# A change to a kernel

A Trainium2 kernel in raw Bass. Each change is traced through the code before it is run; then its result is given, and at the end why.

## The inputs

From the reference program:

~~~python
D_MODEL = 1024
BATCH = 1
SEQ = 1024
DEPTH = 1
DEC_BATCH = 8
DEC_SEQ = 1
PAST_LEN = 8192
PAGE_SIZE = 128
MIX_WIDTH = D_MODEL
SB_WIDTH = MIX_WIDTH // 2
SSM_WIDTH = MIX_WIDTH - SB_WIDTH
SB_HEAD_DIM = 64
SB_HEADS = SB_WIDTH // SB_HEAD_DIM
SB_BIAS_INIT = -8.0
SSM_GROUP = 16
SSM_GROUPS = SSM_WIDTH // SSM_GROUP
SSM_STATE = 64
D_FF = 2816
N_MEM = 256
X_HEADS = 4
X_HEAD_DIM = D_MODEL // X_HEADS
Q_BLOCK = 128
EPS = 1e-6
DT_MIN = 0.001
DT_MAX = 0.1
A_RE_CLIP = -1e-4
kernel_name = 'hymba_stickbreak_s5_macaron_step'
F32 = jnp.float32
~~~

The reference program's inputs, by name, type and shape:

~~~text
x_prompt: float32 [1, 1024, 1024]
x_sample: float32 [8, 1, 1024]
cache_k: float32 [1, 640, 128, 8, 64]
cache_v: float32 [1, 640, 128, 8, 64]
state_ssm_re: float32 [1, 8, 32, 64]
state_ssm_im: float32 [1, 8, 32, 64]
cache_mem_k: float32 [1, 8, 256, 4, 256]
cache_mem_v: float32 [1, 8, 256, 4, 256]
page_table: int32 [8, 64]
mem_prompt: float32 [1, 256, 1024]
g_ffn1: float32 [1, 1024]
w_ffn1_gate: float32 [1, 1024, 2816]
w_ffn1_up: float32 [1, 1024, 2816]
w_ffn1_down: float32 [1, 2816, 1024]
g_mix: float32 [1, 1024]
w_in: float32 [1, 1024, 2048]
sb_bias: float32 [1, 8]
ssm_a_re: float32 [1, 32, 64]
ssm_a_im: float32 [1, 32, 64]
ssm_log_dt: float32 [1, 32]
ssm_b_re: float32 [1, 32, 64, 16]
ssm_b_im: float32 [1, 32, 64, 16]
ssm_c_re: float32 [1, 32, 16, 64]
ssm_c_im: float32 [1, 32, 16, 64]
ssm_d: float32 [1, 512]
w_glu: float32 [1, 512, 512]
b_glu: float32 [1, 512]
g_sb_out: float32 [1, 512]
g_ssm_out: float32 [1, 512]
w_out: float32 [1, 1024, 1024]
g_xattn: float32 [1, 1024]
g_mem: float32 [1, 1024]
w_xq: float32 [1, 1024, 1024]
w_xk: float32 [1, 1024, 1024]
w_xv: float32 [1, 1024, 1024]
w_xo: float32 [1, 1024, 1024]
g_ffn2: float32 [1, 1024]
w_ffn2_gate: float32 [1, 1024, 2816]
w_ffn2_up: float32 [1, 1024, 2816]
w_ffn2_down: float32 [1, 2816, 1024]
g_final: float32 [1024]
~~~

## The kernel

This version passes the check below. Parts that the changes do not touch are left out, as marked.

~~~python
import math
from contextlib import ExitStack
import concourse.bass as bass
from concourse import mybir
from concourse.alu_op_type import AluOpType as ALU
F32 = mybir.dt.float32
F32R = mybir.dt.float32r
I32 = mybir.dt.int32
ACT = mybir.ActivationFunctionType
AX = mybir.AxisListType
ds = bass.ds
P = 128
EPS = 1e-6
KD = 8
NP = 1024
NS = 8
NT = NP + NS
D = 1024
FF = 2816
# ... lines 20 to 22 left out
ALL_TILES = [(0, 344), (344, 344), (688, 344)]
# ... lines 24 to 26 left out
class Stream:
# ... lines 28 to 40 left out
    def load(self, eng, n, c, src, shape=None):
# ... lines 42 to 49 left out
    def next_stage(self, sp, count, stage):
# ... lines 51 to 53 left out
    def hi(self, act, n, c, turn, free=None, used=None):
# ... lines 55 to 59 left out
    def lo(self, dve, n, c):
# ... lines 61 to 63 left out
    def ready(self, pe, n):
# ... lines 65 to 80 left out
class Late:
    def __init__(self, k, name, tiles, src, gain, hi, lo, square=None, acc=None, root=None, mean=None, banks=(), blocks=KD,
                 first=1):
        self.k, self.tiles, self.src, self.gain, self.blocks, self.first_sums = k, tiles, src, gain, blocks, first
        self.has_root = root is not None
        self.hi_, self.lo_, self.square_, self.acc, self.root, self.mean_, self.banks = hi, lo, square, acc, root, mean, banks
        self.hi_done, self.lo_done, self.squared, self.added, self.summed, self.averaged, self.rooted, self.inverse = (
            k.sem(f"{name}_{s}") for s in ("hi_done", "lo_done", "squared", "added", "summed", "averaged", "rooted", "inverse"))
    def at(self, m):
        t, k = divmod(m, self.blocks)
        return (t, k) + tuple(self.tiles[t])
    def count(self):
        return len(self.tiles) * self.blocks
    def hi(self, act, m):
        t, k, t0, n = self.at(m)
        act.activation(self.hi_[:, k, t0:t0 + n], self.src(k, t0, n), ACT.Copy, scale=self.gain(k)).then_inc(self.hi_done, 1)
    def lo(self, v, m):
        t, k, t0, n = self.at(m)
# ... lines 99 to 101 left out
    def operand(self, pe, t, k):
        pe.wait_ge(self.lo_done, t * self.blocks + k + 1)
    def squares(self, act, t):
        t0, n = self.tiles[t]
        act.activation(self.acc[:, t, 0:n], self.src(0, t0, n), ACT.Square).then_inc(self.squared, 1)
        ring = self.square_.shape[1]
        for k in range(1, self.blocks):
            j = t * (self.blocks - 1) + k - 1
            if j >= ring:
                act.wait_ge(self.added, j - ring + 1)
            act.activation(self.square_[:, j % ring, 0:n], self.src(k, t0, n), ACT.Square).then_inc(self.squared, 1)
# ... lines 113 to 121 left out
    def sums(self, pe, t):
# ... lines 123 to 129 left out
        t0, n = self.tiles[t]
# ... lines 131 to 135 left out
    def invert(self, v, t):
        t0, n = self.tiles[t]
        r, x = self.root[:, t0:t0 + n], self.acc[:, t, 0:n]
        v.wait_ge(self.rooted, t + 1)
        v.scalar_tensor_tensor(out=x, in0=r, scalar=-0.5, in1=r, op0=ALU.mult, op1=ALU.mult).then_inc(self.inverse, 1)
        v.wait_ge(self.inverse, 3 * t + 1)
        v.tensor_tensor(x, x, self.mean_[:, t, 0:n], ALU.mult).then_inc(self.inverse, 1)
        v.wait_ge(self.inverse, 3 * t + 2)
        v.scalar_tensor_tensor(out=r, in0=x, scalar=1.5, in1=r, op0=ALU.add, op1=ALU.mult).then_inc(self.inverse, 1)
        v.wait_ge(self.inverse, 3 * t + 3)
    def inverse_rms(self, t):
        t0, n = self.tiles[t]
        return self.root[:, t0:t0 + n]
class Final:
    GROUPS = [(0, 2, P), (2, 3, P), (5, 3, P), (8, 1, NS)]
# ... lines 151 to 155 left out
        self.k, self.tiles, self.acc, self.square = k, tiles, acc, square
# ... lines 157 to 159 left out
        self.mean, self.root, self.step = (k.at(f"y_{n}", [P, 9]) for n in ("mean", "root", "step"))
# ... lines 161 to 167 left out
        t0, n = self.tiles[t]
# ... lines 169 to 172 left out
    def gain_of(self, act, m):
        t, k = divmod(m, KD)
        t0, n = self.tiles[t]
        act.activation(self.scaled[:, k, t0:t0 + n], self.k.xT[:, k, t0:t0 + n], ACT.Copy,
                       scale=self.k.gains[:, 5, k:k + 1]).then_inc(self.gained, 1)
# ... lines 178 to 186 left out
    def sums(self, pe, g):
# ... lines 188 to 200 left out
    def invert(self, v, g):
        b, m, p = self.GROUPS[g]
        r, y, x = self.root[0:p, b:b + m], self.mean[0:p, b:b + m], self.step[0:p, b:b + m]
        v.wait_ge(self.rooted, g + 1)
        v.scalar_tensor_tensor(out=x, in0=r, scalar=-0.5, in1=r, op0=ALU.mult, op1=ALU.mult).then_inc(self.inverse, 1)
        v.wait_ge(self.inverse, 3 * g + 1)
        v.tensor_tensor(x, x, y, ALU.mult).then_inc(self.inverse, 1)
        v.wait_ge(self.inverse, 3 * g + 2)
        v.scalar_tensor_tensor(out=r, in0=x, scalar=1.5, in1=r, op0=ALU.add, op1=ALU.mult).then_inc(self.inverse, 1)
        v.wait_ge(self.inverse, 3 * g + 3)
# ... lines 211 to 240 left out
    def act(self, act):
        self.roots(act, 0)
        self.roots(act, 1)
        for b in range(9):
            self.out_by_act(act, b)
            if b == 3:
                self.roots(act, 2)
                self.roots(act, 3)
    def dve(self, v):
        self.invert(v, 0)
        self.invert(v, 1)
        for b in range(9):
            self.out_by_dve(v, b)
            if b == 3:
                self.invert(v, 2)
                self.invert(v, 3)
# ... lines 257 to 264 left out
class Project:
    def __init__(self, k, name, count, src, hi, lo, tiles, banks, blocks=KD, late=None, more=(), operand=None):
        self.k, self.count, self.src, self.hi_, self.lo_, self.late, self.operand = k, count, src, hi, lo, late, operand
        self.tiles, self.banks, self.blocks = tiles, banks, blocks
        self.w = Stream(k, name, blocks * P, more)
        self.summed = k.sem(f"{name}_summed")
        self.drained = k.sem(f"{name}_drained")
# ... lines 272 to 286 left out
    def act(self, act, drain=None, ahead=True, beside=None):
        T = len(self.tiles)
        def hi(n, c, turn):
# ... lines 290 to 304 left out
        at = (0, 6, 12) if self.late.count() > 15 else (0, 3, 6)
        return at.index(m) if m in at else None
    def act_ahead(self, act):
        if not self.late:
            for n in range(3):
                self.w.hi(act, n, n, n // 2 + 1)
            return
        for m in range(self.late.count()):
            if (n := self.weight_at(m)) is not None:
                self.w.hi(act, n, n, n // 2 + 1)
            self.late.hi(act, m)
        if self.late.has_root:
            for t in range(len(self.tiles)):
                self.late.squares(act, t)
            for t in range(len(self.tiles)):
                self.late.roots(act, t)
    def dve_ahead(self, v):
        if not self.late:
            for n in range(3):
                self.w.lo(v, n, n)
            return
        self.w.lo(v, 0, 0)
        later = {self.late.count() - 4: 1, self.late.count() - 1: 2}
        for m in range(self.late.count()):
            self.late.lo(v, m)
            if m in later:
                self.w.lo(v, later[m], later[m])
        if self.late.has_root:
            for t in range(len(self.tiles)):
                self.late.adds(v, t)
    def dve(self, v, drain=None, ahead=True, beside=None):
        T = len(self.tiles)
# ... lines 337 to 350 left out
    def pe(self, pe, beside=None):
        T = len(self.tiles)
# ... lines 353 to 386 left out
        b, at = divmod(t, self.PERIOD)
# ... lines 388 to 396 left out
        b, at = divmod(t - self.VALUES - (self.PERIOD - 1), self.PERIOD)
# ... lines 398 to 438 left out
        self.sums = k.sem(f"{name}_sums")
# ... lines 440 to 596 left out
        at = lambda name, shape, kb: k.nc.alloc_sbuf_tensor_at(name, shape, F32, offset=k.x_offset + kb * 1024)
# ... lines 598 to 634 left out
        self.tables_in, self.consts, self.biased, self.kept, self.softplus_done, self.sums, self.later, self.within, self.logw, self.done = (
            k.sem(f"lastw_{s}") for s in ("tables_in", "consts", "biased", "kept", "softplus", "sums", "later", "within", "logw", "done"))
# ... lines 637 to 667 left out
    def act(self, act):
        act.wait_ge(self.biased, 1)
        act.preload_act_table_set("natural_log_exp_and_others")
        act.activation(self.e[:, :], self.zb[:, :], ACT.Abs).then_inc(self.kept, 1)
        act.wait_ge(self.kept, 1)
        act.activation(self.e[:, :], self.e[:, :], ACT.Exp, scale=-1.0).then_inc(self.kept, 1)
        act.wait_ge(self.kept, 2)
        act.activation(self.e[:, :], self.e[:, :], ACT.Ln, bias=1.0).then_inc(self.kept, 1)
        act.wait_ge(self.logw, 2)
        act.activation(self.w, self.zb[:, :], ACT.Exp).then_inc(self.done, 1)
# ... lines 678 to 749 left out
class Kernel:
# ... lines 751 to 753 left out
        self.cursor = (nc.sbuf_base + 31) // 32 * 32
        self.persistent()
    def sem(self, name):
        return self.nc.alloc_semaphore(name=name)
    def at(self, name, shape, dt=F32):
        size = 4
        for n in shape[1:]:
            size *= n
        t = self.nc.alloc_sbuf_tensor_at(name, shape, dt, offset=self.cursor)
        self.cursor += (size + 31) // 32 * 32
        return t
# ... lines 765 to 767 left out
        self.xT = self.at("xT", [P, KD, NT])
# ... lines 769 to 774 left out
        self.ones = self.at("ones", [P, P])
        self.gains = self.at("gains", [P, 7, KD])
        self.b_glu = self.at("b_glu", [P, 4])
        self.osT = self.at("osT", [P, 4, NS])
        self.psum = self.ctx.enter_context(nc.psum_tensor("banks", [P, 8 * 512], F32))
        self.ps = [self.psum[:, b * 512:(b + 1) * 512] for b in range(8)]
        self.arena = self.cursor
# ... lines 782 to 810 left out
    def samples_ahead(self):
        nc, a, o, ps, place = self.nc, self.a, self.o, self.ps, self.place
        CH, RING, NFF, FB = 256, 5, FF // 256, FF // P
        T, L, C, G = 16, 8, 16, 32
# ... lines 815 to 831 left out
        mean, inv, fix = (place(f"a_{n}", [P, 8], 141 + i / 32) for i, n in enumerate(("mean", "inv", "fix")))
# ... lines 833 to 836 left out
        proj = place("a_proj", [NS, 2048], 24, ring=True)
# ... lines 838 to 875 left out
        at = {item: n for n, item in enumerate(order)}
# ... lines 877 to 889 left out
        with nc.Block() as block:
# ... lines 891 to 948 left out
            def _(act):
# ... lines 950 to 970 left out
                def silu(c):
# ... lines 972 to 974 left out
                def squares(tb):
                    act.wait_ge(xp_in[tb % 4], 16 * (tb // 4 + 1))
                    for h in range(2):
                        m = 2 * tb + h
                        if m:
                            act.wait_ge(q["p_squared"], m)
                        act.activation(unused[:, :], xp[:, tb % 4, h * 512:(h + 1) * 512], ACT.Square,
                                       accum_out=ss[:, tb, h:h + 1]).then_inc(q["p_squared"], 1)
# ... lines 983 to 1018 left out
                def hi(m):
# ... lines 1020 to 1235 left out
            def _(pe):
# ... lines 1237 to 1242 left out
                def sums(j):
# ... lines 1244 to 1358 left out
    def ffn1(self):
        nc, a, ps = self.nc, self.a, self.ps
        self.cursor = self.arena
        name, tiles, gate, up, down = "ffn", PROMPT_TILES, a["w_ffn1_gate"], a["w_ffn1_up"], a["w_ffn1_down"]
        T, N, GROUPS, DOWNS, DR = 2, NP, FF // 256, 2 * KD, 2
# ... lines 1364 to 1377 left out
        silu = self.sem(f"{name}_silu")
        g_done = self.sem(f"{name}_g_done")
        g_hi = self.sem(f"{name}_g_hi")
        g_lo = self.sem(f"{name}_g_lo")
        down_ps = self.sem(f"{name}_down_ps")
        drained = self.sem(f"{name}_drained")
# ... lines 1384 to 1405 left out
        with nc.Block() as block:
            @block.sync
            def _(sp):
                def load(n):
                    if n < len(units):
                        src, parts = weight_unit(n)
# ... lines 1412 to 1436 left out
            def _(act):
# ... lines 1438 to 1440 left out
                def hi(n):
# ... lines 1442 to 1450 left out
                def beside(t):
                    if (b := plan.sample(t, plan.KEEP)) is not None:
                        d.log_keep(act, b)
                    if (b := plan.sample(t, plan.WEIGH)) is not None:
                        d.weights(act, b)
                    if (b := plan.weighed(t, plan.STORE)) is not None:
                        d.store(act, b)
# ... lines 1458 to 1476 left out
            def _(v):
# ... lines 1478 to 1491 left out
                def beside(t):
                    if (b := plan.sample(t, plan.SOFT)) is not None:
                        d.softplus(v, b)
                    if (b := plan.sample(t, plan.LATER)) is not None:
                        d.later_pages(v, b)
                    if (b := plan.sample(t, plan.LOGW)) is not None:
                        d.log_weights(v, b)
                    if (b := plan.weighed(t, plan.OWN)) is not None:
                        d.own_heads(v, b)
# ... lines 1501 to 1542 left out
            def _(pe):
# ... lines 1544 to 1560 left out
                def down_tile(i, m):
# ... lines 1562 to 1566 left out
                    if k == 0:
                        pe.wait_ge(g_lo, i * (2 * T) + (2 * T + t + 1))
                    before = [x for x in range(m) if DOWN[x] == DOWN[m]]
                    if before:
                        pe.wait_ge(drained, i * DOWNS + before[-1] + 1)
                    elif DOWN[m] in GATE:
                        units_of_gate = min(2 * i + 3, 2 * GROUPS)
                        pe.wait_ge(silu, units_of_gate * T + DOWN[m] - GATE[0] + 1)
                    elif DOWN[m] in UP:
                        pe.wait_ge(g_done, i * (2 * T) + (T + DOWN[m] - UP[0] + 1 + T))
                    elif i:
                        pe.wait_ge(drained, (i - 1) * DOWNS + last_down(DOWN[m]) + 1)
# ... lines 1579 to 1583 left out
                def beside(t):
                    for n in plan.quads(t):
                        d.weigh(pe, n)
                    if (b := plan.weighed(t, plan.COLUMNS)) is not None:
                        d.columns(pe, b)
                    if (b := plan.sample(t, plan.SUMS)) is not None:
                        d.page_sums(pe, b)
                    if (b := plan.sample(t, plan.TRI)) is not None:
                        d.within_page(pe, b)
                unit_tile("gate", 0, 0, 0)
                unit_tile("gate", 0, 0, 1)
                for t in ticks:
# ... lines 1596 to 1598 left out
                    elif at < 8:
                        if i + 1 < GROUPS:
                            unit_tile("gate", i + 1, 0, at - 6)
                    else:
                        for m in range(4 * (at - 8), 4 * (at - 7)):
                            down_tile(i, m)
# ... lines 1605 to 1646 stand in the diff
        SLOT = [[X, Y, Z, Y, X, Z, Y], [X, Z, Y, Z, X, Y, Z]]
        cols = lambda x, half: x[:, half * H:(half + 1) * H].rearrange("p (a n) -> p a n", a=2)
        quarter = lambda t, f, half: cols(t[:, f], half)
        rms = lambda half: cols(root, half)
        def half_slot(t, n):
            return t[n % 6 // 2][:, n % 2 * 512:n % 2 * 512 + 512]
# ... lines 1653 to 1666 left out
        is_first = lambda i: isinstance(i, int) and i == 0
        x = self.xT
        g = lambda k: self.gains[:, gain, k:k + 1]
        with self.nc.Block() as block:
            @block.sync
            def _(sp):
                def pair(i, turn, unit, parts):
                    sp.wait_ge(raw_free, i * 3 + turn)
# ... lines 1675 to 1684 left out
            def _(act):
                def split(i, ph, o):
                    if SUM_FOR[o]:
                        act.wait_ge(s_sum, i * SUMS + 4 * ph + SUM_FOR[o])
# ... lines 1689 to 1694 left out
                    elif ph == 0 and o in (0, 1):
                        if not is_first(i):
                            act.wait_ge(product_ps, i * OPS - (1 if o == 0 else 0))
                    else:
                        act.wait_ge(product_ps, i * OPS + (7 * ph + o - 5))
                    act.activation(half_slot(self.whi, 7 * ph + o), SOURCE[o], ACT.Copy).then_inc(w_hi, 1)
                def split_down(i, f):
                    for r in range(2):
                        act.wait_ge(landed[r], i * 48 + 48)
                    act.wait_ge(product_ps, i * OPS + (10, 12)[f])
                    act.activation(self.whi[1 + f][:, :], raw[f], ACT.Copy).then_inc(w_hi, 1)
                def copy_first(i, ph):
                    if ph:
                        act.wait_ge(combined, i * COMBOS + 5)
                    elif not is_first(i):
                        act.wait_ge(combined, i * COMBOS - (COMBOS - 17))
                    act.wait_ge(product_ps, i * OPS + 7 * ph + 1)
                    act.activation(u1[:, :, :], X, ACT.Copy).then_inc(u_copied, 1)
                def silu_of(i, n):
                    f, half = FS[n]
                    act.wait_ge(combined, i * COMBOS + (4, 6, 9, 11)[n])
                    act.activation(quarter(glo_f, f, half), quarter(glo_f, f, half), ACT.Silu).then_inc(silu, 1)
                def hi_of(i, n):
# ... lines 1718 to 1765 stand in the diff
                            split(i, 0, o)
                        copy_first(i, 0)
                        split(i, 0, 6)
                    split(i, 1, 0)
                    split(i, 1, 1)
                    silu_of(i, 0)
                    split(i, 1, 2)
                    silu_of(i, 1)
                    split(i, 1, 3)
                    silu_of(i, 2)
                    split(i, 1, 4)
# ... lines 1777 to 1789 left out
                    else:
                        for m in range(TILES_DOWN):
                            act.wait_ge(added, i * TILES_DOWN + (m + 1))
# ... lines 1793 to 1797 left out
            def _(v):
                def low(i, ph, o):
                    n = 7 * ph + o
                    v.wait_ge(w_hi, i * LOS + (n + 1))
                    ins = v.tensor_tensor(half_slot(self.wlo, n), SOURCE[o], half_slot(self.whi, n).bitcast(F32), ALU.subtract)
                    ins.then_inc(w_lo, 1)
                def low_down(i, f):
                    v.wait_ge(w_hi, i * LOS + 15 + f)
                    v.tensor_tensor(self.wlo[1 + f][:, :], raw[f], self.whi[1 + f][:, :].bitcast(F32), ALU.subtract).then_inc(w_lo, 1)
                def free_raw(i, n):
                    v.wait_ge(w_lo, i * LOS + n)
                    v.sem_inc(raw_free, 1)
# ... lines 1810 to 1818 left out
                def sum4(i, ph):
                    v.wait_ge(s_sum, i * SUMS + 4 * ph + 3)
                    v.tensor_tensor(a12, a12, a11, ALU.subtract).then_inc(s_sum, 1)
# ... lines 1822 to 1831 left out
                def part(i, ph, j):
                    v.wait_ge(product_ps, i * OPS + (7 * ph + j + 1))
                def second(i, ph, base):
                    v.wait_ge(u_copied, i * 2 + ph + 1)
                    part(i, ph, 1)
                    combine(i, base, u2[:, :, :], u1[:, :, :], SLOT[ph][1])
                def third(i, ph, base):
                    part(i, ph, 2)
                    combine(i, base, u3[:, :, :], u2[:, :, :], SLOT[ph][2], done=base - 1)
                def weighted(i, ph, n, t, f, half, base):
                    combine(i, base, quarter(t, f, half), quarter(t, f, half), rms(half), ALU.mult, done=base - 1)
                    if ph:
                        v.wait_ge(silu, i * 4 + n + 1)
# ... lines 1845 to 1866 left out
                def lo_of(i, n):
                    f, half = FS[n]
                    v.wait_ge(g_hi, i * 4 + n + 1)
                    v.tensor_tensor(quarter(glo, f, half), quarter(glo_f, f, half), quarter(ghi, f, half).bitcast(F32), ALU.subtract).then_inc(g_lo, 1)
                def drain(i, m):
                    t, k = divmod(m, KD)
                    t0, n = tiles[t]
                    y = x[:, k, t0:t0 + n]
# ... lines 1875 to 1931 stand in the diff
                    low(i, 1, 2)
                    c22(i, 0, 7)
                    low(i, 1, 3)
                    c12(i, 0, 10)
                    low(i, 1, 4)
                    low(i, 1, 5)
                    sum4(i, 1)
                    low(i, 1, 6)
                    free_raw(i, 14)
                    second(i, 1, 12)
                    third(i, 1, 13)
                    c21(i, 1, 14)
                    low_down(i, 0)
                    c11(i, 1, 17)
# ... lines 1946 to 1953 stand in the diff
                    for m in range(TILES_DOWN):
                        drain(i, m)
                        if m == 5 and not last:
                            begin(i + 1, 0)
                        if last and m:
# ... lines 1959 to 1963 left out
            def _(pe):
                def product(i, ph, j, free=None, count=0):
                    n = 7 * ph + j
                    start = is_first(i) and ph == 0
                    pe.wait_ge(w_lo, i * LOS + (n + 1))
                    if free is not None:
# ... lines 1970 to 1977 stand in the diff
                                                k == 0, k == KH - 1)
                    last.then_inc(product_ps, 1)
                def square_sums(t):
# ... lines 1981 to 2004 stand in the diff
                    product(i, 1, 0, combined, i * COMBOS + 5)
                    product(i, 1, 1, combined, i * COMBOS + 8)
                    product(i, 1, 2, combined, i * COMBOS + 10)
                    product(i, 1, 3, combined, i * COMBOS + 12)
                    product(i, 1, 4, u_copied, i * 2 + 2)
                    product(i, 1, 5, combined, i * COMBOS + 13)
                    product(i, 1, 6, combined, i * COMBOS + 14)
                    pe.wait_ge(w_lo, i * LOS + 16)
                    for m in range(TILES_DOWN):
                        t, k = divmod(m, KD)
                        t0, n = tiles[t]
                        if k == 0:
                            pe.wait_ge(g_lo, i * 4 + (2 if t == 0 else 4))
                        earlier = [y for y in range(m) if DOWN[y] == DOWN[m]]
                        if earlier:
                            pe.wait_ge(added, i * TILES_DOWN + (earlier[-1] + 1))
                        elif DOWN[m] in (2, 3):
                            pe.wait_ge(combined, i * COMBOS + 21)
                        elif DOWN[m] in (4, 5):
                            pe.wait_ge(combined, i * COMBOS + 24)
                        elif first:
                            pe.wait_ge(late.averaged, T)
                        else:
                            pe.wait_ge(added, i * TILES_DOWN)
# ... lines 2029 to 2035 left out
    def project_in(self):
        nc, a = self.nc, self.a
        self.cursor = self.arena
# ... lines 2039 to 2042 left out
        self.cursor = self.after_qkvu - 4 * 4096
        square, acc, mean = (self.at(f"in_{n}", [P, 2, 512]) for n in ("square", "acc", "mean"))
        root = self.place("in_root", [P, NP], 128)
        late = Late(self, "in_n", PROMPT_TILES, lambda k, t0, n: self.xT[:, k, t0:t0 + n],
                    lambda k: self.gains[:, 1, k:k + 1], hhi, hlo, square, acc, root, mean, [6, 7])
        proj = Project(self, "in", 16, lambda n, c, half: a["w_in"].rearrange("(k p) n -> p k n", p=P)[:, :, ds(n * P, P)],
                       hhi, hlo, PROMPT_TILES, [0, 1, 2, 3, 4, 5], late=late)
        self.last = last = LastKeys(self, self.place("last_q", [P, 512], 132), self.place("last_pages", [1, 64], 134, I32))
        with nc.Block() as block:
# ... lines 2052 to 2065 left out
            def _(v):
# ... lines 2067 to 2071 left out
                def beside(n):
                    for chunk in last.chunks(n):
                        last.score(v, chunk)
# ... lines 2075 to 2078 left out
    def attention(self):
        nc, a, o, ps = self.nc, self.a, self.o, self.ps
        self.cursor = self.after_qkvu
# ... lines 2082 to 2106 left out
        items = []
# ... lines 2108 to 2274 left out
        nc, a, o, ps = self.nc, self.a, self.o, self.ps
        T, L, C, G = 16, 8, 16, 32
        XW, SW = P + 40, P + 1
        place = self.place
# ... lines 2279 to 2593 left out
    def place(self, name, shape, kb, dt=F32, ring=False):
        off = (self.ring_start if ring else self.arena) + int(kb * 1024) // 32 * 32
        size = 4
        for n in shape[1:]:
            size *= n
        assert off + size <= (self.ring_end if ring else self.nc.sbuf_usable_end), name
        return self.nc.alloc_sbuf_tensor_at(name, shape, dt, offset=off)
    def memory(self):
        nc, a, o, ps = self.nc, self.a, self.o, self.ps
        NM = 256
        place = self.place
# ... lines 2605 to 2612 left out
        late = Late(self, "m_n", [(0, NM)], lambda k, t0, n: mT[:, k, t0:t0 + n], lambda k: self.gains[:, 3, k:k + 1], hhi, hlo,
                    place("m_square", [P, 2, NM], 81), place("m_acc", [P, 1, NM], 83), place("m_root", [P, NM], 84),
                    place("m_mean", [P, 1, NM], 85), [4], first=0)
        square = place("mn_square", [P, 8, 344], 109)
# ... lines 2617 to 2624 left out
        proj = Project(self, "m", 16, lambda n, c, half: view(("w_xk", "w_xv")[c % 2])[:, :, ds(half * P, P)],
# ... lines 2626 to 2628 left out
        with nc.Block() as block:
# ... lines 2630 to 2638 left out
            def _(act):
# ... lines 2640 to 2644 left out
                def beside(n):
                    if n in (1, 2, 3, 4):
                        i, t = NORMS[n - 1]
                        if i == 0:
                            act.wait_ge(joined, 1)
                        halves[i].squares(act, t)
                    if n in (5, 6, 7, 8):
                        i, t = NORMS[n - 5]
                        halves[i].roots(act, t)
# ... lines 2654 to 2659 left out
            def _(v):
                proj.credits_dve(v)
                proj.credits_drain(v)
                v.wait_ge(mT_sb, 4)
                def drain(n, c, t, t0, size, bank):
                    dst = (self.mkT, mvT)[n % 2]
                    v.tensor_tensor(dst[:, n // 2, :], ps[bank][:, 0:size], late.inverse_rms(0), ALU.mult).then_inc(proj.drained, 1)
                def beside(n):
                    if n in (2, 3, 4, 5):
                        i, t = NORMS[n - 2]
                        halves[i].adds(v, t)
                    if n in (7, 8, 9, 10):
                        i, t = NORMS[n - 7]
                        half = halves[i]
                        half.invert(v, t)
                        t0, size = half.tiles[t]
                        for k in range(4):
                            x = half.src(k, t0, size)
                            v.tensor_tensor(x, x, half.inverse_rms(t), ALU.mult).then_inc(mixed, 1)
                proj.dve(v, drain, beside=beside)
            @block.tensor
            def _(pe):
# ... lines 2682 to 2688 left out
                def beside(n):
                    if n in (5, 6, 7, 8):
                        i, t = NORMS[n - 5]
                        halves[i].sums(pe, t)
                proj.pe(pe, beside)
                pe.wait_ge(proj.drained, 16 + 3)
                pe.wait_ge(halves[1].averaged, 3)
                for i in range(8):
                    j, b, half = i // 4, i // 2 % 2, i % 2
                    if i >= 4:
                        pe.wait_ge(out_sb, i - 3)
                    for m in range(4):
# ... lines 2701 to 2710 stand in the diff
                proj.sp(sp)
                proj.w.next_stage(sp, KD, next_stage)
                if after:
# ... lines 2714 to 2720 stand in the diff
                proj.credits_drain(v)
# ... lines 2722 to 2728 stand in the diff
    def mix(self):
        place = self.place
        hi = place("mix_hi", [P, KD, NT], 0, F32R)
        lo = place("mix_lo", [P, KD, NT], 81, F32R)
        late = Late(self, "mix_n", ALL_TILES, lambda k, t0, n: (self.oT, self.ossm)[k // 4][:, k % 4, t0:t0 + n],
                    lambda k: self.gains[:, 6, k:k + 1], hi, lo)
        self.add_product("mix", "w_out", hi, lo, "xq", late, lambda sp: sp.wait_ge(self.memory_stored, 32))
    def cross_queries(self):
        nc, a, place = self.nc, self.a, self.place
        self.xhi = place("x_hi", [P, KD, NT], 0, F32R)
        self.xlo = place("x_lo", [P, KD, NT], 64.5, F32R)
        self.qT = place("x_qT", [P, KD, NT], 97)
        root = place("x_root", [P, NT], 129.5)
        acc = place("x_acc", [P, 3, 344], 133.75)
        mean = place("x_mean", [P, 3, 344], 33)
        square = place("x_square", [P, 2, 344], 37.25)
        late = Late(self, "x_n", ALL_TILES, lambda k, t0, n: self.xT[:, k, t0:t0 + n],
                    lambda k: self.gains[:, 2, k:k + 1], self.xhi, self.xlo, square, acc, root, mean, [6, 7])
        proj = Project(self, "xq", KD, lambda n, c, half: a["w_xq"].rearrange("(k p) n -> p k n", p=P)[:, :, ds(n * P, P)],
                       self.xhi, self.xlo, ALL_TILES, [0, 1, 2, 3, 4, 5], late=late)
        with nc.Block() as block:
# ... lines 2750 to 2756 left out
            def _(v):
                proj.credits_dve(v)
                proj.credits_drain(v)
                def drain(n, c, t, t0, size, bank):
                    v.tensor_tensor(self.qT[:, n, t0:t0 + size], self.ps[bank][:, 0:size], late.inverse_rms(t),
                                    ALU.mult).then_inc(proj.drained, 1)
                proj.dve(v, drain)
# ... lines 2764 to 2766 left out
    def cross(self):
        nc, a, ps, place = self.nc, self.a, self.ps, self.place
# ... lines 2769 to 2774 left out
        sums = place("c_sums", [P, 2, 4], 44.8)
# ... lines 2776 to 2794 left out
        with nc.Block() as block:
# ... lines 2796 to 2927 left out
            def _(pe):
# ... lines 2929 to 2973 left out
                for first in (0, 4):
                    pe.wait_ge(q["padded"], first + 4)
                    for c in range(4):
                        pe.wait_ge(v_in[first + c], 16)
                    for k in range(2):
                        for half in range(2):
                            for c in range(4):
                                b = first + c
                                ins = pe.matmul(ps[2 + half][32 * c:32 * c + 32, :], pad[:, b, k], values[b][:, k, half * 512:(half + 1) * 512],
                                                start=first == 0 and k == 0, stop=first == 4 and k == 1)
# ... lines 2984 to 2987 left out
                ins.then_inc(q["columns"], 1)
def build(nc, a, o):
    k = Kernel(nc, a, o)
    with k.ctx:
        for phase in (
# ... lines 2993 to 2999 stand in the diff
_INS = ["x_prompt", "x_sample", "cache_k", "cache_v", "state_ssm_re", "state_ssm_im", "cache_mem_k", "cache_mem_v",
        "page_table", "mem_prompt", "g_ffn1", "w_ffn1_gate", "w_ffn1_up", "w_ffn1_down", "g_mix", "w_in", "sb_bias",
        "ssm_a_re", "ssm_a_im", "ssm_log_dt", "ssm_b_re", "ssm_b_im", "ssm_c_re", "ssm_c_im", "ssm_d", "w_glu",
        "b_glu", "g_sb_out", "g_ssm_out", "w_out", "g_xattn", "g_mem", "w_xq", "w_xk", "w_xv", "w_xo", "g_ffn2",
        "w_ffn2_gate", "w_ffn2_up", "w_ffn2_down", "g_final"]
# ... lines 3005 to 3027 left out
    for name, shape, _ in _OUTS:
# ... lines 3029 to 3032 left out
~~~

## The check

Each version is built for the chip and then run in the instruction-level simulator with its race detector on. The run must end, and the outputs must be finite and agree with the reference within bounds. A version can fail by a data race, a semaphore race, a deadlock, NaN or inf, wrong values, a read of memory that it has not written, or a refusal by the build. The simulator fills memory that was never written with NaN and refuses most reads of bytes that still belong to an earlier tile.

## Change 1, to the kernel above

~~~diff
--- before.py
+++ after.py
@@ -1605,42 +1605,102 @@
                     beside(t)
                 for t in range(plan.TICKS, plan.TICKS + plan.PERIOD):
                     beside(t)
+    def seven_operands(self, name):
+        H, KH = NT // 2, KD // 2
+        block = KH * H * 4 / 1024
+        where = {"b11": (4, 5), "t2": (6, 7), "t3": (0, 1), "t4": (2, 12), "b21": (3, 8), "t1": (9, 13), "b22": (10, 11)}
+        hi = [self.place(f"{name}_{x}_hi", [P, KH, H], block * h, F32R) for x, (h, _) in where.items()]
+        lo = [self.place(f"{name}_{x}_lo", [P, KH, H], block * l, F32R) for x, (_, l) in where.items()]
+        sums = {x: self.place(f"{name}_{x}", [P, KH, H], block * (16 if x == "t3" else l)) for x, (_, l) in where.items()}
+        return hi, lo, [sums[x] for x in where], self.place(f"{name}_acc", [P, 3, 344], 14 * block)
+    def seven_ahead(self, proj, gain):
+        tiles = ALL_TILES
+        H, KH = NT // 2, KD // 2
+        B11, T2, T3, T4, _, T1, _ = range(7)
+        hi, lo, total, acc = self.seven_operands("xo_next")
+        b12 = self.place("xo_next_b12", [P, KH, H], 15 * KH * H * 4 / 1024)
+        square = self.place("xo_next_square", [P, 2, 344], 14 * KH * H * 4 / 1024 + 4.03125)
+        b11_hi, b11_lo, b12_in, t1_sum, t2_sum, t2_hi, t2_lo, t3_sum, t4_sum, squared, added = (self.sem(f"xo_next_{n}") for n in (
+            "b11_hi", "b11_lo", "b12_in", "t1_sum", "t2_sum", "t2_hi", "t2_lo", "t3_sum", "t4_sum", "squared", "added"))
+        x = self.xT
+        g = lambda k: self.gains[:, gain, k:k + 1]
+        def act(eng):
+            def beside(n):
+                for t, (t0, size) in enumerate(tiles):
+                    eng.wait_ge(proj.drained, len(proj.banks) + 3 * n + t + 1)
+                    j = 3 * (n - 1) + t
+                    if j >= 2:
+                        eng.wait_ge(added, j - 1)
+                    eng.activation(square[:, j % 2, 0:size] if n else acc[:, t, 0:size], x[:, n, t0:t0 + size], ACT.Square).then_inc(squared, 1)
+                k = n % KH
+                if n < KH:
+                    eng.activation(hi[B11][:, k], x[:, k, 0:H], ACT.Copy, scale=g(k)).then_inc(b11_hi, 1)
+                    eng.activation(b12[:, k], x[:, k, H:NT], ACT.Copy, scale=g(k)).then_inc(b12_in, 1)
+                else:
+                    eng.wait_ge(t2_sum, k + 1)
+                    eng.activation(hi[T2][:, k], total[T2][:, k], ACT.Copy).then_inc(t2_hi, 1)
+            return beside
+        def dve(v):
+            def beside(n):
+                k = n % KH
+                if n >= KH:
+                    v.wait_ge(proj.drained, len(proj.banks) + 3 * n + 3)
+                    v.scalar_tensor_tensor(out=total[T2][:, k], in0=x[:, n, H:NT], scalar=g(n), in1=total[T1][:, k], op0=ALU.mult,
+                                           op1=ALU.add).then_inc(t2_sum, 1)
+                    v.scalar_tensor_tensor(out=total[T3][:, k], in0=x[:, n, H:NT], scalar=g(n), in1=b12[:, k], op0=ALU.mult,
+                                           op1=ALU.subtract).then_inc(t3_sum, 1)
+                    v.wait_ge(t2_sum, k + 1)
+                    v.scalar_tensor_tensor(out=total[T4][:, k], in0=x[:, n, 0:H], scalar=g(n), in1=total[T2][:, k], op0=ALU.mult,
+                                           op1=ALU.subtract).then_inc(t4_sum, 1)
+                    v.wait_ge(t2_hi, k + 1)
+                    v.wait_ge(t4_sum, k + 1)
+                    v.tensor_tensor(lo[T2][:, k], total[T2][:, k], hi[T2][:, k].bitcast(F32), ALU.subtract).then_inc(t2_lo, 1)
+                for t, (t0, size) in enumerate(tiles):
+                    j = 3 * (n - 1) + t
+                    if n:
+                        v.wait_ge(squared, 3 * n + t + 1)
+                        if n > 1:
+                            v.wait_ge(added, j - 2)
+                        v.tensor_tensor(acc[:, t, 0:size], acc[:, t, 0:size], square[:, j % 2, 0:size], ALU.add).then_inc(added, 1)
+                if n < KH:
+                    v.wait_ge(b11_hi, k + 1)
+                    v.scalar_tensor_tensor(out=lo[B11][:, k], in0=x[:, k, 0:H], scalar=g(k), in1=hi[B11][:, k].bitcast(F32), op0=ALU.mult,
+                                           op1=ALU.subtract).then_inc(b11_lo, 1)
+                    v.wait_ge(b12_in, k + 1)
+                    v.scalar_tensor_tensor(out=total[T1][:, k], in0=x[:, k, 0:H], scalar=g(k), in1=b12[:, k], op0=ALU.mult,
+                                           op1=ALU.subtract).then_inc(t1_sum, 1)
+            return beside
+        return act, dve
     def ffn_by_seven(self, name, gate, up, down, gain):
         a, ps = self.a, self.ps
-        self.cursor = self.arena
         tiles = ALL_TILES
         T, N = len(tiles), NT
         GROUPS = FF // 256
         TILES_DOWN = KD * T
         H, S, KH = NT // 2, NT // 4, KD // 2
         OPS, LOS, COMBOS = 14, 16, 26
-        names = ("b11", "t2", "t3", "t4", "b21", "t1", "b22")
-        bhi = [self.at(f"{name}_{x}_hi", [P, KH, H], F32R) for x in names]
-        blo = [self.at(f"{name}_{x}_lo", [P, KH, H], F32R) for x in names]
         B11, T2, T3, T4, B21, T1, B22 = range(7)
+        bhi, blo, total, acc = self.seven_operands(name)
+        arena_off = 14 * KH * H * 4 / 1024
+        self.cursor = self.arena + 14 * KH * H * 4
         ghi = self.at(f"{name}_ghi", [P, 2, N], F32R)
         glo = self.at(f"{name}_glo", [P, 2, N], F32R)
-        arena_off = 14 * KH * H * 4 / 1024
-        blo_f = [self.place(f"{name}_{x}", [P, KH, H], (7 + j) * KH * H * 4 / 1024) for j, x in enumerate(names)]
         ghi_f = self.place(f"{name}_g_temp", [P, 2, N], arena_off)
         glo_f = self.place(f"{name}_g", [P, 2, N], arena_off + 8.0625)
-        acc = self.place(f"{name}_acc", [P, T, 344], arena_off)
         mean = self.place(f"{name}_mean", [P, T, 344], arena_off + 4.03125)
-        b12 = self.place(f"{name}_b12", [P, KH, H], arena_off + 8.0625)
         root = self.at(f"{name}_root", [P, N])
         u1 = self.at(f"{name}_u1", [P, 2, S])
         u2 = self.at(f"{name}_u2", [P, 2, S])
         u3 = self.at(f"{name}_u3", [P, 2, S])
         s1 = self.at(f"{name}_s1", [P, KH * P])
-        square = acc
         y_acc = self.place(f"{name}_y_acc", [P, T, 344], 70)
         y_square = self.place(f"{name}_y_square", [P, 2, 344], 75)
-        late = Late(self, f"{name}_n", tiles, None, None, None, None, square, acc, root, mean, [6, 7, 6])
+        late = Late(self, f"{name}_n", tiles, None, None, None, None, None, acc, root, mean, [6, 7])
         final = Final(self, tiles, y_acc, y_square)
         landed = self.landed_ahead["ffn2"]
-        b_hi, b12_in, b_sum, b_lo, squared, square_used, raw_free, s_sum, w_hi, w_lo, product_ps, u_copied, combined, silu, g_hi, g_lo, \
+        b_hi, b_lo, raw_free, s_sum, w_hi, w_lo, product_ps, u_copied, combined, silu, g_hi, g_lo, \
             down_ps, added = (self.sem(f"{name}_{s}") for s in (
-                "b_hi", "b12_in", "b_sum", "b_lo", "squared", "square_used", "raw_free", "s_sum", "w_hi", "w_lo", "product_ps", "u_copied",
+                "b_hi", "b_lo", "raw_free", "s_sum", "w_hi", "w_lo", "product_ps", "u_copied",
                 "combined", "silu", "g_hi", "g_lo", "down_ps", "added"))
         DOWN = 3 * [6, 7, 2, 3, 4, 5] + 3 * [6, 7]
         X, Y, Z = (self.psum[:, b * 512:(b + 2) * 512].rearrange("p (a n) -> p a n", a=2)[:, :, 0:S] for b in (0, 2, 4))
@@ -1718,48 +1778,33 @@
                     f, half = FS[n]
                     act.wait_ge(combined, i * COMBOS + (16, 19, 23, 26)[n])
                     act.activation(quarter(ghi, f, half), quarter(glo_f, f, half), ACT.Copy).then_inc(g_hi, 1)
-                def squares(t):
-                    t0, n = tiles[t]
-                    for k in range(KD):
-                        j = t * KD + k
-                        if j >= 2:
-                            act.wait_ge(square_used, j - 1)
-                        act.activation(square[:, j % 2, 0:n], x[:, k, t0:t0 + n], ACT.Square).then_inc(squared, 1)
                 def mean_of(t):
                     n = tiles[t][1]
                     act.wait_ge(late.summed, t + 1)
                     act.activation(mean[:, t, 0:n], ps[(6, 7, 6)[t]][:, 0:n], ACT.Copy, scale=1.0 / D, bias=EPS).then_inc(late.averaged, 1)
-                def operand(b, src, ready):
+                def operand(b, src, scale=lambda k: 1.0):
                     for k in range(KH):
-                        if ready is not None:
-                            act.wait_ge(b_sum, ready + k + 1)
-                        act.activation(bhi[b][:, k], src(k)[0], ACT.Copy, scale=src(k)[1]).then_inc(b_hi, 1)
+                        act.activation(bhi[b][:, k], src(k), ACT.Copy, scale=scale(k)).then_inc(b_hi, 1)
                 split(0, 0, 0)
-                operand(B11, lambda k: (x[:, k, 0:H], g(k)), None)
-                for k in range(KH):
-                    act.activation(b12[:, k], x[:, k, H:N], ACT.Copy, scale=g(k)).then_inc(b12_in, 1)
                 split(0, 0, 1)
-                operand(T2, lambda k: (blo_f[T2][:, k], 1.0), 4)
+                operand(T3, lambda k: total[T3][:, k])
                 split(0, 0, 2)
-                operand(T3, lambda k: (blo_f[T3][:, k], 1.0), 12)
+                operand(T4, lambda k: total[T4][:, k])
+                mean_of(0)
                 split(0, 0, 3)
-                operand(T4, lambda k: (blo_f[T4][:, k], 1.0), 8)
-                squares(0)
-                operand(B21, lambda k: (x[:, KH + k, 0:H], g(KH + k)), None)
-                operand(T1, lambda k: (blo_f[T1][:, k], 1.0), 0)
-                operand(B22, lambda k: (x[:, KH + k, H:N], g(KH + k)), None)
+                act.wait_ge(b_lo, KH)
+                copy_first(0, 0)
+                operand(B21, lambda k: x[:, KH + k, 0:H], lambda k: g(KH + k))
                 split(0, 0, 4)
-                split(0, 0, 5)
-                copy_first(0, 0)
-                split(0, 0, 6)
-                squares(1)
-                mean_of(0)
-                squares(2)
                 mean_of(1)
                 mean_of(2)
                 for t, (t0, n) in enumerate(tiles):
                     act.wait_ge(late.averaged, t + 1)
                     act.activation(root[:, t0:t0 + n], mean[:, t, 0:n], ACT.Abs_reciprocal_sqrt).then_inc(late.rooted, 1)
+                operand(T1, lambda k: total[T1][:, k])
+                split(0, 0, 5)
+                split(0, 0, 6)
+                operand(B22, lambda k: x[:, KH + k, H:N], lambda k: g(KH + k))
                 def body(i, last):
                     if not is_first(i):
                         for o in (2, 3, 4, 5):
@@ -1875,57 +1920,46 @@
                     v.wait_ge(down_ps, i * TILES_DOWN + (m + 1))
                     v.scalar_tensor_tensor(out=y, in0=ps[DOWN[m]][:, 0:n], scalar=0.5, in1=y, op0=ALU.mult,
                                            op1=ALU.add).then_inc(added, 1)
-                def operand_sum(b, k, src, kd, in1, op):
-                    v.scalar_tensor_tensor(out=blo_f[b][:, k], in0=src, scalar=g(kd), in1=in1, op0=ALU.mult,
-                                           op1=op).then_inc(b_sum, 1)
-                def operand_lo(b, hi_count):
+                def operand_lo(b, j, blocks=range(KH)):
+                    for k in blocks:
+                        v.wait_ge(b_hi, KH * j + k + 1)
+                        v.tensor_tensor(blo[b][:, k], total[b][:, k], bhi[b][:, k].bitcast(F32), ALU.subtract).then_inc(b_lo, 1)
+                def scaled_lo(b, j, c0):
                     for k in range(KH):
-                        v.wait_ge(b_hi, hi_count + k + 1)
-                        v.tensor_tensor(blo[b][:, k], blo_f[b][:, k], bhi[b][:, k].bitcast(F32), ALU.subtract).then_inc(b_lo, 1)
-                def scaled_lo(b, hi_count, k0, c0):
-                    for k in range(KH):
-                        v.wait_ge(b_hi, hi_count + k + 1)
-                        v.scalar_tensor_tensor(out=blo[b][:, k], in0=x[:, k0 + k, c0:c0 + H], scalar=g(k0 + k), in1=bhi[b][:, k].bitcast(F32),
+                        v.wait_ge(b_hi, KH * j + k + 1)
+                        v.scalar_tensor_tensor(out=blo[b][:, k], in0=x[:, KH + k, c0:c0 + H], scalar=g(KH + k), in1=bhi[b][:, k].bitcast(F32),
                                                op0=ALU.mult, op1=ALU.subtract).then_inc(b_lo, 1)
                 sum1(0, 0)
                 low(0, 0, 0)
                 sum3(0, 0)
                 sum2(0, 0)
-                scaled_lo(B11, 0, 0, 0)
-                for k in range(KH):
-                    v.wait_ge(b12_in, k + 1)
-                    operand_sum(T1, k, x[:, k, 0:H], k, b12[:, k], ALU.subtract)
-                for k in range(KH):
-                    v.wait_ge(b_sum, k + 1)
-                    operand_sum(T2, k, x[:, KH + k, H:N], KH + k, blo_f[T1][:, k], ALU.add)
-                for k in range(KH):
-                    v.wait_ge(b_sum, 4 + k + 1)
-                    operand_sum(T4, k, x[:, KH + k, 0:H], KH + k, blo_f[T2][:, k], ALU.subtract)
+                operand_lo(T3, 0, range(2))
                 low(0, 0, 1)
-                operand_lo(T2, 4)
-                for k in range(KH):
-                    operand_sum(T3, k, x[:, KH + k, H:N], KH + k, b12[:, k], ALU.subtract)
+                operand_lo(T3, 0, range(2, KH))
                 low(0, 0, 2)
-                operand_lo(T3, 8)
+                operand_lo(T4, 1)
                 low(0, 0, 3)
-                operand_lo(T4, 12)
-                scaled_lo(B21, 16, KH, 0)
-                operand_lo(T1, 20)
-                scaled_lo(B22, 24, KH, H)
+                second(0, 0, 1)
+                scaled_lo(B21, 2, 0)
                 low(0, 0, 4)
+                third(0, 0, 2)
+                operand_lo(T1, 3)
                 low(0, 0, 5)
+                sum4(0, 0)
+                low(0, 0, 6)
+                free_raw(0, 7)
+                scaled_lo(B22, 4, H)
+                for t in range(T):
+                    late.invert(v, t)
                 def body(i, last):
                     if not is_first(i):
                         for o in (2, 3, 4, 5):
                             low(i, 0, o)
-                    sum4(i, 0)
-                    low(i, 0, 6)
-                    free_raw(i, 7)
-                    second(i, 0, 1)
-                    third(i, 0, 2)
-                    if is_first(i):
-                        for t in range(T):
-                            late.invert(v, t)
+                        sum4(i, 0)
+                        low(i, 0, 6)
+                        free_raw(i, 7)
+                        second(i, 0, 1)
+                        third(i, 0, 2)
                     c21(i, 0, 3)
                     begin(i, 1)
                     c11(i, 0, 5)
@@ -1946,8 +1980,8 @@
                     lo_of(i, 0)
                     low_down(i, 1)
                     free_raw(i, 16)
+                    lo_of(i, 1)
                     c22(i, 1, 20)
-                    lo_of(i, 1)
                     c12(i, 1, 24)
                     lo_of(i, 2)
                     lo_of(i, 3)
@@ -1970,8 +2004,8 @@
                         pe.wait_ge(free, count)
                     out, whi, wlo = SLOT[ph][j], half_slot(self.whi, n), half_slot(self.wlo, n)
                     for k in range(KH):
-                        if start:
-                            pe.wait_ge(b_lo, KH * j + k + 1)
+                        if start and j > 1:
+                            pe.wait_ge(b_lo, KH * (j - 2) + k + 1)
                         for q in range(2):
                             last = three_passes(pe, out[:, q], whi[:, k * P:(k + 1) * P], wlo[:, k * P:(k + 1) * P],
                                                 bhi[j][:, k, q * S:(q + 1) * S], blo[j][:, k, q * S:(q + 1) * S],
@@ -1981,24 +2015,19 @@
                     n = tiles[t][1]
                     if t == 2:
                         pe.wait_ge(late.averaged, 1)
-                    for k in range(KD):
-                        pe.wait_ge(squared, t * KD + k + 1)
-                        ins = pe.matmul(ps[(6, 7, 6)[t]][:, 0:n], self.ones[:, :], square[:, (t * KD + k) % 2, 0:n], start=k == 0, stop=k == KD - 1)
-                        ins.then_inc(square_used, 1)
-                    pe.wait_ge(square_used, (t + 1) * KD)
-                    pe.sem_inc(late.summed, 1)
+                    pe.matmul(ps[(6, 7, 6)[t]][:, 0:n], self.ones[:, :], acc[:, t, 0:n], start=True, stop=True).then_inc(late.summed, 1)
                 def body(i, last):
                     first = is_first(i)
                     prior = lambda n: () if first else (combined, i * COMBOS - (COMBOS - n))
+                    if first:
+                        square_sums(0)
+                        square_sums(1)
                     product(i, 0, 0, *prior(17))
                     product(i, 0, 1, *(() if first else (added, i * TILES_DOWN - (TILES_DOWN - 18))))
                     product(i, 0, 2)
                     if first:
-                        square_sums(0)
+                        square_sums(2)
                     product(i, 0, 3, combined, i * COMBOS + 1)
-                    if first:
-                        square_sums(1)
-                        square_sums(2)
                     product(i, 0, 4, u_copied, i * 2 + 1)
                     product(i, 0, 5, combined, i * COMBOS + 2)
                     product(i, 0, 6, combined, i * COMBOS + 3)
@@ -2701,10 +2730,11 @@
                         ins = pe.transpose(ps[4 + i % 4][:, m * P:(m + 1) * P], (self.mkT, mvT)[j][:, half * 4 + m, b * P:(b + 1) * P],
                                            self.ident[:, :])
                     ins.then_inc(turned, 1)
-    def add_product(self, name, weight, hi, lo, next_stage, late=None, after=None):
+    def add_product(self, name, weight, hi, lo, next_stage, late=None, after=None, ahead=None):
         nc, a = self.nc, self.a
         proj = Project(self, name, KD, lambda n, c, half: a[weight].rearrange("(k p) n -> p k n", p=P)[:, :, ds(n * P, P)],
                        hi, lo, ALL_TILES, [0, 1, 2, 3, 4, 5], late=late)
+        act_ahead, dve_ahead = ahead(proj) if ahead else (None, None)
         with nc.Block() as block:
             @block.sync
             def _(sp):
@@ -2714,7 +2744,7 @@
                     after(sp)
             @block.scalar
             def _(act):
-                proj.act(act)
+                proj.act(act, beside=act_ahead(act) if ahead else None)
             @block.vector
             def _(v):
                 proj.credits_dve(v)
@@ -2722,7 +2752,7 @@
                 def add(n, c, t, t0, size, bank):
                     x = self.xT[:, ds(n, 1), t0:t0 + size]
                     v.tensor_tensor(x, x, self.ps[bank][:, 0:size].rearrange("p (a n) -> p a n", a=1), ALU.add).then_inc(proj.drained, 1)
-                proj.dve(v, add)
+                proj.dve(v, add, beside=dve_ahead(v) if ahead else None)
             @block.tensor
             def _(pe):
                 proj.pe(pe)
@@ -2993,7 +3023,7 @@
                 k.samples_ahead,
                 k.ffn1,
                 k.project_in, k.attention, k.ssm, k.memory, k.mix, k.cross_queries, k.cross,
-                lambda: k.add_product("xo", "w_xo", k.xhi, k.xlo, "ffn2"),
+                lambda: k.add_product("xo", "w_xo", k.xhi, k.xlo, "ffn2", ahead=lambda proj: k.seven_ahead(proj, 4)),
                 lambda: k.ffn_by_seven("ffn2", a["w_ffn2_gate"], a["w_ffn2_up"], a["w_ffn2_down"], 4)):
             with nc.cleanup_on_exit():
                 phase()
~~~

### Trace

1. Hunks in order.
- `seven_operands`: places hi, lo and sum tensors of the seven operands in 8.0625 KiB blocks, and `acc` at block 14.
- `seven_ahead`: work beside the "xo" product. It adds eleven semaphores, a two-slot `square`, `b12` at block 15, and per-`n` closures for ACT and DVE.
- `ffn_by_seven` allocations: the operand lists come from `seven_operands`; the `b12_in`, `b_sum`, `squared` and `square_used` semaphores go.
- ACT prologue: the `squares` and B11/T2 copies go, `copy_first(0, 0)` moves behind a `b_lo` wait, and the order changes.
- DVE prologue: only T3, T4, B21, T1 and B22 lows remain; first-trip work moves out of `body`; `lo_of(i, 1)` moves ahead of `c22(i, 1, 20)`.
- PE: `b_lo` is waited on only for j > 1; the square sums become one matmul per tile on banks 6, 7, 6.
- `add_product` gains `ahead`; `build` passes it for "xo" with gain 5th index 4.

2. Block map. KH * H * 4 = 4 * 516 * 4 = 8256 bytes, or 8.0625 KiB. While "xo" runs, `xhi` holds 0 to 32.25 KiB (blocks 0 to 3) and `xlo` holds 64.5 to 96.75 KiB (blocks 8 to 11). The ahead work writes b11 in 4 and 5, t2 in 6 and 7, t4 sum in 12, t1 sum in 13, acc and square in 14, b12 in 15 and t3 sum in 16. None of these touches `xhi` or `xlo`. Within block 14, acc is 3 * 344 * 4 = 4128 bytes and square starts at +4.03125 KiB, which is exactly 4128, so they are disjoint.

3. Does t3's sum in block 16 get overwritten early in ffn2? `root` starts there at byte 0, `u1` at 4128 and `u2` at 6208, all inside the 8256 bytes or nearly so. `copy_first(0, 0)` follows `act.wait_ge(b_lo, KH)`, and the first four `b_lo` increments are T3's lows, so the sum has been read. `root` is written later on the same queue. `second` waits on `u_copied`, which follows that wait. This closes.

4. ffn2 `b_lo` counts: T3, T4, B21, T1, B22 in that order, matching PE's `KH * (j - 2) + k + 1` for j = 2 to 6. `b_hi` indices 0 to 4 follow the same ACT order. B11 and T2 come from the previous phase. The counts match.

5. Now the square ring in `seven_ahead`, with j = 3 * (n - 1) + t and slot j % 2. ACT waits `added >= j - 1` before square j when j >= 2, meaning add j - 2 has finished, which frees the slot. DVE waits `squared >= 3 * n + t + 1`, and for n > 1 `added >= j - 2`, the previous add on the same acc tile. The data ordering is right.

6. First trips. n = 0: ACT writes acc[0..2] directly, `squared` = 3, then B11 hi and b12. DVE adds nothing and makes B11 lo and the t1 sum. n = 1: ACT does j = 0, 1 freely. For j = 2 it waits `added >= 1`. DVE in `beside(1)` skips the `n >= KH` block, reaches the adds at once, and its add j = 0 needs only `squared >= 4`. That add releases ACT. Only afterwards does DVE wait on `b11_hi`, which ACT raises after its squares. No cycle here.

7. n = 2 gives j = 3, 4, 5 and n = 3 gives j = 6, 7, 8. DVE again adds first. At the end of `beside(3)`, `added` = 9 and `squared` = 12.

8. Middle trip n = 4, k = 0, where the branch changes. ACT, in queue order:
- j = 9 waits `added >= 8`: passes.
- j = 10 waits `added >= 9`: passes.
- j = 11 waits `added >= 10`.
- Only after the loop come `eng.wait_ge(t2_sum, k + 1)` and the hi[T2] copy with `.then_inc(t2_hi, 1)`.

DVE, in queue order: wait on `proj.drained`, the t2 sum, the t3 sum, the t4 sum, then `v.wait_ge(t2_hi, k + 1)`, i.e. 1. The adds loop stands after this block.

9. Can anything else raise `added` to 10 or `t2_hi` to 1? `added` is raised only by the DVE tensor_tensor in the adds loop; nine such adds exist for n = 1 to 3, and the tenth is in `beside(4)` behind the `t2_hi` wait. `t2_hi` is raised only by ACT's copy, behind the j = 11 wait. The semaphores are local to `seven_ahead` and no credit is given. ACT waits for DVE's add 9, and DVE waits for ACT's T2 hi copy. That is a closed cycle.

10. Could the unseen body of `Project` avoid it? `Project.act` and `Project.dve` decide when each `beside(n)` is called, but both waits are inside one call on each queue. The Trainium skill describes each engine as having its own instruction stream, so neither queue can skip its wait. The t2 sum needs T1 and B12-type data from n = 0 only, so reaching `beside(4)` does not change the cycle. Both queues stop whatever the placement, provided that n = 4 is called; KD = 8 products are made and the T2 work depends on n from 4 to 7.

11. Remaining places. The removed `squares` waits go together with their producers. PE's single matmul on acc reads data finished in the previous phase. For t = 2, bank 6 is reused after `late.averaged >= 1`, and ACT's `mean_of(0)` comes after `split(0, 0, 2)`, T3 and T4 copies, which need `product_ps` only from earlier products as far as printed. Moving `lo_of(i, 1)` before `c22(i, 1, 20)` makes DVE wait `g_hi >= 2`, raised by ACT after `combined >= 19`; combos up to 19 come from `c11(i, 1, 17)`, whose exact span is in omitted lines.

12. Forecast: the certain fault is the cycle at n = 4 in the "xo" phase, on every schedule and before ffn2 begins. The addresses and counts examined elsewhere hold, so the kernel should be stopped by deadlock.

Verdict before the run: it deadlocks (chance of passing: 3 in 100).

### Result

The version deadlocked.

~~~text
DeadlockException: Deadlock detected!
simulate(): machine quiescent with 42 timeline(s) still parked — deadlock:
  core 0 I-32410: parked on SemWait { wait: SyncWait { sync_type: semaphore, id: 134, ant_name: Some("xo_next_added"), wait_mode: sem_ge_imm, wait_value: Some(10), wait_reg: None }, receive_overhead_ns: 8 }
  core 0 I-32542: parked on SemWait { wait: SyncWait { sync_type: semaphore, id: 129, ant_name: Some("xo_next_t2_hi"), wait_mode: sem_ge_imm, wait_value: Some(1), wait_reg: None }, receive_overhead_ns: 11 }
  core 0 I-33159: parked on SemWait { wait: SyncWait { sync_type: semaphore, id: 123, ant_name: Some("xo_drained"), wait_mode: sem_ge_imm, wait_value: Some(22), wait_reg: None }, receive_overhead_ns: 29 }
[cut]
~~~

## Why change 1 failed

Another version passed the same check. Against the failing version:

~~~diff
--- before.py
+++ after.py
@@ -1617,9 +1617,9 @@
         tiles = ALL_TILES
         H, KH = NT // 2, KD // 2
         B11, T2, T3, T4, _, T1, _ = range(7)
-        hi, lo, total, acc = self.seven_operands("xo_next")
+        hi, lo, total, acc = self.seven = self.seven_operands("ffn2")
         b12 = self.place("xo_next_b12", [P, KH, H], 15 * KH * H * 4 / 1024)
-        square = self.place("xo_next_square", [P, 2, 344], 14 * KH * H * 4 / 1024 + 4.03125)
+        square = self.place("xo_next_square", [P, 3, 344], 14 * KH * H * 4 / 1024 + 4.03125)
         b11_hi, b11_lo, b12_in, t1_sum, t2_sum, t2_hi, t2_lo, t3_sum, t4_sum, squared, added = (self.sem(f"xo_next_{n}") for n in (
             "b11_hi", "b11_lo", "b12_in", "t1_sum", "t2_sum", "t2_hi", "t2_lo", "t3_sum", "t4_sum", "squared", "added"))
         x = self.xT
@@ -1629,9 +1629,9 @@
                 for t, (t0, size) in enumerate(tiles):
                     eng.wait_ge(proj.drained, len(proj.banks) + 3 * n + t + 1)
                     j = 3 * (n - 1) + t
-                    if j >= 2:
-                        eng.wait_ge(added, j - 1)
-                    eng.activation(square[:, j % 2, 0:size] if n else acc[:, t, 0:size], x[:, n, t0:t0 + size], ACT.Square).then_inc(squared, 1)
+                    if j >= 3:
+                        eng.wait_ge(added, j - 2)
+                    eng.activation(square[:, j % 3, 0:size] if n else acc[:, t, 0:size], x[:, n, t0:t0 + size], ACT.Square).then_inc(squared, 1)
                 k = n % KH
                 if n < KH:
                     eng.activation(hi[B11][:, k], x[:, k, 0:H], ACT.Copy, scale=g(k)).then_inc(b11_hi, 1)
@@ -1661,7 +1661,7 @@
                         v.wait_ge(squared, 3 * n + t + 1)
                         if n > 1:
                             v.wait_ge(added, j - 2)
-                        v.tensor_tensor(acc[:, t, 0:size], acc[:, t, 0:size], square[:, j % 2, 0:size], ALU.add).then_inc(added, 1)
+                        v.tensor_tensor(acc[:, t, 0:size], acc[:, t, 0:size], square[:, j % 3, 0:size], ALU.add).then_inc(added, 1)
                 if n < KH:
                     v.wait_ge(b11_hi, k + 1)
                     v.scalar_tensor_tensor(out=lo[B11][:, k], in0=x[:, k, 0:H], scalar=g(k), in1=hi[B11][:, k].bitcast(F32), op0=ALU.mult,
@@ -1680,7 +1680,7 @@
         H, S, KH = NT // 2, NT // 4, KD // 2
         OPS, LOS, COMBOS = 14, 16, 26
         B11, T2, T3, T4, B21, T1, B22 = range(7)
-        bhi, blo, total, acc = self.seven_operands(name)
+        bhi, blo, total, acc = self.seven
         arena_off = 14 * KH * H * 4 / 1024
         self.cursor = self.arena + 14 * KH * H * 4
         ghi = self.at(f"{name}_ghi", [P, 2, N], F32R)
~~~

The cycle lies in `beside(4)` of the "xo" phase, between two in-order queues. By then the adds of n = 1, 2 and 3 have brought `added` to 9.

On ACT, j = 3 * (4 - 1) + t gives 9, 10 and 11. `eng.wait_ge(added, j - 1)` asks for 8, 9 and 10. The third wait parks, and the copy that raises `t2_hi` stands after this loop. On DVE, `v.wait_ge(t2_hi, k + 1)` asks for 1, and the adds that would bring `added` to 10 stand after it.

The message names both waits: `xo_next_added` at 10 (I-32410) and `xo_next_t2_hi` at 1 (I-32542). The parked `xo_drained` wait at 22 is likely a consequence.

The repair gives `square` three slots, with `if j >= 3:`, `eng.wait_ge(added, j - 2)` and `j % 3` on both sides. The waits become 7, 8 and 9, all met by nine adds. At n = 5 they are 10, 11 and 12, which `beside(4)` supplies. This cures the cycle. The same diff also hands the operand tensors to ffn2 through `self.seven` instead of placing them a second time; that changes no wait in `beside` and has no part in this deadlock. The third slot fits: 4128 bytes of acc plus 4128 of square fill the 8256-byte block.

The rule comes from the code's wait counts and from the Trainium skill's big-picture page: each engine has its own instruction stream, joined only by semaphores. A chip would hang too, though that was not run.

The trace in hindsight. The forecast was right. Steps 8 and 9 decided it, and the message shows their exact values: `added` at 10 and `t2_hi` at 1.

Step 10 has an aside that holds for n = 4 but is false for the t2 sums as a whole: "The t2 sum needs T1 and B12-type data from n = 0 only". Its second input is `total[T1][:, k]`, and k = n % KH runs 0 to 3 over n = 4 to 7, so T1 from n = 0 to 3 is needed; n = 0 alone serves only n = 4. `b12` is read by the t3 sum and enters t2 only through T1. The cycle is unaffected.

Step 11 rests on left-out lines for `split`'s waits and the span of `c11`. The deadlock comes before ffn2, so this run does not settle them. Nor does it settle step 4's reading of B11 and T2 in ffn2: the failing version places those tensors again under new names, the passing one shares them, and the trace did not examine that difference.

To carry over. When one engine fills a ring several slots per call and the other frees it, compare the slots filled per call with the ring's depth. If the freeing engine first waits for something the filler produces after its fills, a ring shallower than one call's fills closes a cycle.
